# Layer with RWKV, convolution and attention branches, layer norms and feed-forward

A Trainium2 kernel in Tile, and a series of changes to it. Each change is traced through the code, then its result is given.

The kernel loads `xT`, keeps each dense operand as a high and a low F32R tile, and forms every dense product from three tensor-engine matmuls per 128-row block. Python generators emit the RWKV, convolution, attention and projection streams interleaved, and posted events such as `XC` and `XA` fix the order in which code is emitted. Tiles come from tagged pools (`t2`, `z`, `l2`, `a2` in SBUF, `d`, `fg`, `fl` in PSUM), and the framework derives slots and semaphores from reads and writes. `proj_ln` adds the projected blocks to the residual tiles, sums blocks and squares over partitions by matmuls with a ones matrix, and normalises each 260-column half. The feed-forward stage then makes 44 chunks, gates them in pairs, and feeds the output projection.

## The inputs

The reference program's inputs, by name, type and shape:

~~~text
x_prompt: float32 [1, 512, 1024]
x_sample: float32 [8, 1, 1024]
state_shift: float32 [1, 8, 1, 1792]
state_wkv: float32 [1, 8, 8, 64, 64]
state_conv: float32 [1, 8, 30, 512]
cache_swa_a: float32 [1, 8, 128, 2, 4, 64]
cache_swa_b: float32 [1, 8, 512, 2, 4, 64]
cache_swa_c: float32 [1, 8, 1024, 2, 4, 64]
state_ffn: float32 [1, 8, 2, 5632]
w_in: float32 [1, 1024, 8192]
rwkv_mu: float32 [1, 1792]
rwkv_w0: float32 [1, 512]
rwkv_w_up: float32 [1, 64, 512]
rwkv_a0: float32 [1, 512]
rwkv_a_up: float32 [1, 64, 512]
rwkv_g_up: float32 [1, 128, 512]
rwkv_k_k: float32 [1, 512]
rwkv_k_a: float32 [1, 512]
rwkv_r_k: float32 [1, 8, 64]
rwkv_ln_g: float32 [1, 512]
rwkv_ln_b: float32 [1, 512]
w_rwkv_out: float32 [1, 512, 1024]
conv_dw: float32 [1, 31, 512]
conv_dw_b: float32 [1, 512]
conv_ln_g: float32 [1, 512]
conv_ln_b: float32 [1, 512]
w_conv_out: float32 [1, 512, 1024]
w_attn_out: float32 [1, 256, 1024]
gate_b: float32 [1, 3, 1024]
w_o: float32 [1, 1024, 1024]
ln1_g: float32 [1, 1024]
ln1_b: float32 [1, 1024]
w_ffn_in: float32 [1, 1024, 5632]
ffn_dw: float32 [1, 3, 5632]
ffn_dw_b: float32 [1, 5632]
w_ffn_out: float32 [1, 2816, 1024]
ln2_g: float32 [1, 1024]
ln2_b: float32 [1, 1024]
~~~

## The kernel

This version passes the check below. Parts that the changes do not touch are left out, as marked.

~~~python
import math
from collections import deque
from contextlib import ExitStack
import numpy as np
import concourse.bass as bass
import concourse.tile as tile
from concourse import mybir
F32 = mybir.dt.float32
F32R = mybir.dt.float32r
AF = mybir.ActivationFunctionType
ALU = mybir.AluOpType
AX = mybir.AxisListType
NT = 520
HB = 260
ALPHA = 2.0 ** 0.25
EXPC = math.exp(-0.5)
LN_EPS = 1e-5
GN_EPS = 64e-5
SCALE = 0.125
NEG = -1.0e30
R_ORDER = [12, 13, 4, 5, 6, 7, 0, 1, 2, 3, 8, 9, 10, 11]
G_ORDER = [1, 2, 0]
B_ORDER = [1, 2, 0]
N_EARLY = 0
N_R = 0
Z_ORDER = (R_ORDER[:N_R] + [c for j in range(4) for c in (18 + j, 14 + j)] + R_ORDER[N_R:]
# ... lines 27 to 31 left out
_PP = [('mu', 14), ('w0', 4), ('a0', 4), ('k_k', 4), ('k_a', 4), ('r_k', 4), ('gng', 4), ('gnb', 4),
# ... lines 33 to 38 left out
NPP = _o
# ... lines 40 to 43 left out
    def add(name, a):
        full = np.zeros((128, a.shape[1]), np.float32)
        full[:a.shape[0]] = a
        out.append((name, full))
# ... lines 48 to 77 left out
    def place(lst):
        off, o = {}, 0
        for n, a in lst:
            off[n] = (o, a.shape[1])
            o += a.shape[1]
        return off, np.concatenate([a for _, a in lst], 1).astype(np.float32)
    return place(plain) + place(out)
COFF, CST, ROFF, CSR = make_consts()
NCST, NCSR = CST.shape[1], CSR.shape[1]
IN_SHAPES = {
# ... lines 88 to 90 left out
    'sffn': (128, 44, 8, 2), 'swkv': (4, 128, 512), 'kx': (10, 128, 512), 'vx': (10, 128, 512),
    'ca': (8, 128 * 512), 'cb': (8, 512 * 512), 'cc': (8, 1024 * 512),
}
OUT_SHAPES = {
    'yT': (8, 128, NT), 'o_shift': (128, 14, 9), 'o_wkvp': (128, 256), 'o_wkvs': (4, 128, 512),
    'o_convp': (4, 128, 30), 'o_convs': (4, 128, 8 * 31), 'o_ka': (2, 2, 128, 128),
    'o_kb': (2, 2, 2, 128, 512), 'o_new': (128, 18, 8),
    'o_ca': (8, 127 * 512), 'o_cb': (8, 511 * 512), 'o_cc': (8, 1024 * 512),
    'o_ffn': (128, 44, 10), 'o_ffs': (128, 44, 8, 2),
}
def build(tc, nc, I, O):
    V, S, T, G = nc.vector, nc.scalar, nc.tensor, nc.gpsimd
    st = ExitStack()
    HP = 1000000
    NZ, NF, NL, NA = 18, 24, 10, 5
    PD, PA, PG = 3, 2, 3
    LOW = 100000
    AHEAD = (0, 5, 6)
    YG = 7
    GT2 = ()
    LQ = nc.gpsimd
    YK, YI, YL, YA = 20, 50, 8, 4
    def hp(more=0):
        return tc.high_priority(HP + more)
    cp = st.enter_context(tc.tile_pool(name="cp", bufs=1))
    wp = st.enter_context(tc.tile_pool(name="wp", bufs=2))
    pool = st.enter_context(tc.tile_pool(name="pool", bufs=NF))
    ph = ExitStack()
    sp = ph.enter_context(tc.tile_pool(name="sp", bufs=2))
    pd = st.enter_context(tc.tile_pool(name="pd", bufs=PD, space=bass.MemoryType.PSUM))
    pf = st.enter_context(tc.tile_pool(name="pf", bufs=3, space=bass.MemoryType.PSUM))
    dr = st.enter_context(tc.tile_pool(name="dr", bufs=2, space=bass.MemoryType.DRAM))
    def t2(name, shape=(128, NT), dt=F32):
        return pool.tile(list(shape), dt, tag="t2", name=name)
    def z2(name, shape=(128, NT), dt=F32):
        return pool.tile(list(shape), dt, tag="z", bufs=NZ, name=name)
    def l2(name, shape=(128, NT), dt=F32):
        return pool.tile(list(shape), dt, tag="l2", bufs=NL, name=name)
    def a2(name, shape=(128, NT), dt=F32):
        return pool.tile(list(shape), dt, tag="a2", bufs=NA, name=name)
    def fg(name):
        return pf.tile([128, 512], F32, tag="fg", bufs=PG, name=name)
    def fl(name):
        return pf.tile([128, 512], F32, tag="fl", bufs=PA, name=name)
    def act(out, in_, func=AF.Copy, **kw):
        return S.activation(out, in_, func, **kw)
    def tt(out, a, b, op):
        return V.tensor_tensor(out, a, b, op=op)
    def stt(out, a, s, b, op0=ALU.mult, op1=ALU.add):
        return V.scalar_tensor_tensor(out, a, s, b, op0=op0, op1=op1)
    def ts(out, a, s1, s2, op0=ALU.mult, op1=ALU.add):
        return V.tensor_scalar(out, a, s1, s2, op0=op0, op1=op1)
    otz, xiz = t2, t2
    H1, J1, H2, J2 = (1,), range(2,8), (0,1), (7,)
    W = ''
# ... lines 146 to 153 left out
    HS = (slice(0, HB), slice(HB, NT))
    def hact(out, ps, *a, **kw):
        for h in range(2):
            act(out[:, HS[h]], ps[h], *a, **kw)
    def htt(out, ps, b):
        for h in range(2):
            tt(out[:, HS[h]], ps[h], b[:, HS[h]], ALU.mult)
    def hstt(x, a, ps):
        for h in range(2):
            stt(x[:, HS[h]], x[:, HS[h]], a, ps[h])
    x_hi = cp.tile([128, 8, NT], F32R, tag="xh", name="x_hi")
    x_lo = cp.tile([128, 8, NT], F32R, tag="xl", name="x_lo")
    pp = cp.tile([128, NPP], F32, name="pp")
    cst = cp.tile([128, NCST], F32, name="cst")
    csr = cp.tile([128, NCSR], F32R, name="csr")
    def cache_pieces():
        for nm, rows, skip, cut in (('a', 127, 1, 127), ('b', 511, 1, 73), ('c', 1024, 0, 64)):
            for b in range(8):
                for r in range(0, rows, cut):
                    yield (O['o_c' + nm][b:b + 1, r * 512:(r + cut) * 512],
                           I['c' + nm][b:b + 1, (skip + r) * 512:(skip + r + cut) * 512])
    pieces = cache_pieces()
    def cache_step(n=1):
        for _ in range(n):
            pc = next(pieces, None)
            if pc is not None:
                nc.sync.dma_start(*pc)
    nload = [0]
    def split(hi, lo, src):
        act(hi, src)
        return tt(lo, src, hi.bitcast(F32), ALU.subtract)
    def split1(alloc, name, src):
        hi = alloc(f"{name}h", dt=F32R)
        lo = alloc(f"{name}l", dt=F32R)
        split(hi, lo, src)
        return hi, lo
    def parts(key, alloc, name, src):
        return (src,) if key in W else split1(alloc, name, src)
    def wload(src, n):
        raw = wp.tile([128, 8, 128], F32, tag="raw", bufs=2, name="raw")
        with tc.issue_after(x_load.ins):
            ins = nc.sync.dma_start(raw[:, :n].rearrange("p k m -> p (k m)"), src)
        nload[0] += 1
        if nload[0] > 1 and late:
            with tc.issue_after(ins.ins):
                late.popleft()()
        elif nload[0] > 6:
            with tc.issue_after(ins.ins):
                cache_step(2 if nload[0] % 3 == 0 else 1)
        return raw
    def wsplit(raw, n, where=None):
        if where is None:
            where = [[wp.tile([128, 8, 128], F32R, tag=t, name=t) for t in ("whi", "wlo")]]
        ks, k0 = [], 0
        for hi, lo in where:
            m = min(hi.shape[1], n - k0)
            if m > 0:
                split(hi[:, :m], lo[:, :m], raw[:, k0:k0 + m])
                ks += [(hi[:, k], lo[:, k]) for k in range(m)]
            k0 += m
        return ks
    def wunit(src, n, where=None):
        with hp():
            return wsplit(wload(src, n), n, where)
    def wz(*allocs):
        return [[alloc("wz", (128, 4, 128), F32R) for _ in range(2)] for alloc in allocs]
    late = deque()
    w0 = []
    with hp():
        whi0, wlo0 = [wp.tile([128, 8, 128], F32R, tag=t, name=t) for t in ("whi", "wlo")]
        raw0 = wp.tile([128, 8, 128], F32, tag="raw", bufs=2, name="raw")
        nload[0] += 1
        for k in range(8):
            xr = t2(f"xr{k}")
            x_load = nc.sync.dma_start(xr, I['xT'][:, k, :])
            if k < 2:
# ... lines 230 to 234 left out
    def P(name, i=0, n=1):
        o = PPO[name] + i
        return pp[:, o:o + n]
    def C(name, rows=128):
        o, n = COFF[name]
        return cst[:rows, o:o + n]
    def R(name, rows=128):
        o, n = ROFF[name]
        return csr[:rows, o:o + n]
    ident = C('ident')
    XS = [(x_hi[:, k, :], x_lo[:, k, :]) for k in range(8)]
    sshift = sp.tile([128, 14, 8], F32, name="sshift", bufs=1)
    omu = sp.tile([128, 14], F32, name="omu", bufs=1)
    gbh = sp.tile([128, 24], F32, name="gbh", bufs=1)
    oma = sp.tile([128, 4], F32, name="oma", bufs=1)
    def load_pp():
        nc.sync.dma_start(pp, I['pp'])
        ts(omu, P('mu', 0, 14), -1.0, 1.0)
        V.tensor_scalar(gbh, P('gb', 0, 24), 0.5, None, op0=ALU.mult)
        ts(oma, P('k_a', 0, 4), -1.0, 1.0)
    def load_csr(o, n):
        raw = t2(f"csr{o}")[:, :n]
        nc.sync.dma_start(raw, I['csr'][:, o:o + n])
        act(csr[:, o:o + n], raw)
    lor = []
    def lora_load(l):
        raw = t2(f"lr{l}", (128, 4, 128))
        nc.sync.dma_start(raw.rearrange("p k m -> p (k m)"), I['lora'][l])
        lor.append(parts("l", lambda n, dt: t2(n, (128, 4, 128), dt), f"lw{l}", raw))
    def load_first():
        load_pp()
        nc.sync.dma_start(sshift, I['sshift'])
        if N_R:
            for l in range(3):
                lora_load(l)
# ... lines 270 to 275 left out
    epsb = cp.tile([128, 2], F32, name="epsb")
    V.memset(epsb[:, 0:1], LN_EPS)
    V.memset(epsb[:, 1:2], GN_EPS)
    last_mm, last_one, nmm, stages = [None], [None], [0], deque()
    def mm3(ps, w, X, first, last, halves):
        for i, h in enumerate(halves):
            for k, ((hi, lo), (xh, xl)) in enumerate(zip(w, X)):
                for q, (a, x) in enumerate(((hi, xh), (hi, xl), (lo, xh))):
                    with ExitStack() as es:
                        if last_mm[0] is not None:
                            es.enter_context(tc.issue_after(last_mm[0].ins))
                        nmm[0] += 1
                        if stages and nmm[0] >= NS:
                            es.enter_context(tc.issue_after(stages.popleft().ins))
                            nmm[0] = 0
                        last_mm[0] = T.matmul(ps[i], lhsT=a, rhs=x[:, HS[h]], start=first and k == 0 and q == 0,
                                              stop=last and k == len(w) - 1 and q == 2)
    def dps(n=2):
        return [pd.tile([128, 512], F32, tag="d", name="ps")[:, :HB] for h in range(n)]
    def densemm(ps, w, X, first=True, last=True, halves=(0, 1)):
        with tc.high_priority(-LOW):
            mm3(ps, w, X, first, last, halves)
    def dense(w, X):
        ps = dps()
        densemm(ps, w, X)
        return ps
    zi = [0]
    def zchunk():
        i = zi[0]
        zi[0] += 1
        w = w0 if i == 0 else wunit(I['wz'][i], 8)
        return dense(w, XS)
    def mmh(name, lhsT, X, psl=None, start=True, stop=True, rows=128):
        r = []
        if len(X) == 1:
            lhsT = lhsT.bitcast(F32)
        for h in range(2):
            p_ = fg(f"{name}{h}") if psl is None else psl[h]
            for i, x in enumerate(X):
                T.matmul(p_[:rows, :HB], lhsT=lhsT, rhs=x[:, HS[h]], start=start and i == 0,
                         stop=stop and i == len(X) - 1)
            r.append(p_)
        return r
    CY = []
    ZM, CU, qkv, mg, ks = {}, [], {}, [], []
    XR, XC, XA, XM = [], [], [], []
    OT = []
    inv = []
    last_m = [None]
    shp = sp.tile([128, 14, 9], F32, name="shp", bufs=1)
    smp = sp.tile([128, 6, 4, 8], F32, name="smp", bufs=1)
    pct = sp.tile([128, 4, 8], F32, name="pct", bufs=1)
    def rchunk(c):
        psv = zchunk()
        ze = z2(f"ze{c}")
        zm = z2(f"zm{c}")
        with hp():
            hact(ze, psv)
            hact(zm, psv, AF.Identity, scale=omu[:, c:c + 1])
        stt(zm[:, 1:512], ze[:, 0:511], P('mu', c), zm[:, 1:512])
        stt(zm[:, 512:520], sshift[:, c, :], P('mu', c), zm[:, 512:520])
        G.tensor_copy(shp[:, c, :], ze[:, 511:520])
        return zm
    def lora(l, p, X, out, *a, **kw):
        for h in range(2):
            ps = fg("lor")[:, :HB]
            wx = ((0, 0), (0, 1), (1, 0))[:2 * len(X) - 1]
            for i, (w, x) in enumerate(wx):
                T.matmul(ps, lhsT=lor[l][w][:, p, :], rhs=X[x][:, HS[h]], start=i == 0, stop=i == len(wx) - 1)
            act(out[:, HS[h]], ps, *a, **kw)
    gs, bdv = [], []
    gt2 = l2
    sqkv = sp.tile([128, 18, 8], F32, name="sqkv", bufs=1)
    stat = [sp.tile([128, 2, 4, 2, 4], F32, name=f"stat{f}", bufs=1) for f in range(2)]
    OF = [[], []]
    def tok(x, i, fam):
        return x[:, i * 128:(i + 1) * 128] if fam == 0 else x[:, i:512:4]
    def res(x, i):
        return x[:, i * 130:i * 130 + 128]
    def hact_res(out, ps):
        for h in range(2):
            act(out.rearrange("p (i n) -> p i n", i=4)[:, :, h * 65:h * 65 + 65],
                ps[h].rearrange("p (n i) -> p i n", i=4))
    def queue(mms):
        prev = None
        for mm in mms:
            with ExitStack() as es:
                if prev is not None:
                    es.enter_context(tc.issue_after(prev.ins))
                prev = mm()
        return prev
# ... lines 367 to 369 left out
        def mm(a, pr, g):
            o = a * 64
            if fam == 0:
                return lambda: T.matmul(ps[a][:, pr, lo:256], lhsT=qkv[0][0][pr][o:o + 64, i * 128:(i + 1) * 128],
                                        rhs=qkv[0][1][pr][o:o + 64, (i - 1) * 128 + lo:(i + 1) * 128],
                                        start=True, stop=True)
            return lambda: T.matmul(ps[a][:, pr, g * 128:(g + 1) * 128], lhsT=res(qkv[1 + g][0][pr], i)[o:o + 64],
                                    rhs=res(qkv[1 + g][1][pr], i)[o:o + 64], start=True, stop=True)
# ... lines 378 to 392 left out
    def values(fam, i, s, VT):
        kbs = (1,) if (fam == 0 and i == 0) else (0, 1)
        PTs = []
        for pr in range(2):
            pt = fl("pt").rearrange("p (a b c) -> p a b c", a=2, b=2)
            PT = a2("PT", (128, 2, 2, 128))
# ... lines 399 to 413 left out
    def exchange(fam, t):
        a = [stat[0][:, fam, t].rearrange("p q h -> p (q h)"),
             stat[1][32 * t:32 * t + 32, fam].rearrange("p i q h -> p i (q h)")]
        G.dma_start(a[1 - fam], a[fam])
    def family(fam, VT):
        for i in range(4):
            s = scores(fam, i)
            yield YA
            values(fam, i, s, VT(i))
            if fam == 0:
                exchange(0, i)
            yield YA
    def spread(q):
        ex = sp.tile([128, 2, 32, 2], F32, tag="ex", name="ex")
        src = smp[:, q].rearrange("p a b -> p (a b)")
        tt(ex, src[:, None, :, None].to_broadcast([128, 2, 32, 2]),
           C('pm')[:, None, None, :].to_broadcast([128, 2, 32, 2]), ALU.mult)
        ps = fl("spr")
        T.matmul(ps[:, :64], lhsT=ex.rearrange("p a b c -> p (a b c)"), rhs=C('E'), start=True, stop=True)
        return ps
    def stream_rwkv():
# ... lines 435 to 452 left out
        for p in range(4):
            g = t2(f"g{p}")
            lora(2, p, gx, g)
            gd = dr.tile([128, NT], F32, tag=f"gd{p}", bufs=1, name=f"gd{p}")
# ... lines 457 to 489 left out
        def seg(x, sb):
            return x[:, sb * 256:sb * 256 + 256].rearrange("p (s j) -> p s j", j=64)
        dX = [[dr.tile([128, 4, 512], F32, tag=f"d{i}{sb}", bufs=1, name=f"d{i}{sb}") for i in range(4)]
              for sb in range(2)]
        vd = dr.tile([128, 4, NT], F32, tag="vd", bufs=1, name="vd")
        scr = dr.tile([2, 2, 2, 16, 1024], F32, tag="scr", bufs=1, name="scr")
        scx = dr.tile([2, 2, 16, 64, 64], F32, tag="scx", bufs=1, name="scx")
        sct = dr.tile([2, 2, 16, 1024], F32, tag="sct", bufs=1, name="sct")
# ... lines 498 to 504 left out
        NB = {}
# ... lines 506 to 572 left out
        bd = dr.tile([128, NT], F32, tag="bd", bufs=1, name="bd")
        G.dma_start(bd, bsv)
        bdv.extend((bd, vd))
        nd = sp.tile([128, 32, 32], F32, tag="nd", bufs=1, name="nd")
        G.dma_start(nd.rearrange("p i j -> p (i j)"), scr.rearrange("a b s c e -> (a b s c) e"))
        xd = sp.tile([128, 32, 32], F32, tag="xd", bufs=1, name="xd")
# ... lines 579 to 601 left out
        XI = {}
        for sb in range(2):
            T1 = t2("T1", (128, 16, 32))
            X = [xiz(f"X{sb}{i}", (128, 4, 2, 64)) for i in range(2)]
# ... lines 606 to 640 left out
        L = {}
        heads = [(p, par) for p in range(4) for par in range(2)]
        def stage(k, n, ins):
            if n >= C0 and k in SG:
                stages.append(ins)
        def reload(n):
            sb, c = n // 4, n % 4
            L[n] = [t2(f"rl{i}", (128, 4, 128)) for i in range(4)]
            for x, d in zip(L[n], dX[sb]):
                LQ.dma_start(x, d[:, :, c * 128:(c + 1) * 128])
            vc = sp.tile([128, 4, 64], F32, tag="vc", name="vc")
            LQ.dma_start(vc, vd[:, :, n * 64:n * 64 + 64])
            L[n].append(vc)
        for sb in range(2):
            for c in range(4):
                first = sb == 0 and c == 0
                n = sb * 4 + c
                A_ = lambda par, p: L[n][par][:, p]
                B_ = lambda p: L[n][2][:, p]
                K_ = lambda p, i: L[n][3][:, p, i * 64:i * 64 + 64]
                X_ = lambda p: XI[sb][p // 2][:, c, p % 2, :]
# ... lines 662 to 692 left out
                qs = sp.tile([128, 256], F32, tag="qs", name="qs")
# ... lines 694 to 715 left out
                Sn = sp.tile([128, 4, 64], F32, tag="S", name="S")
# ... lines 717 to 730 left out
    def stream_gn():
# ... lines 732 to 736 left out
        for h in range(2):
            sl = slice(h * 256, 256 + h * 264)
            n = 256 + h * 8
            if h:
                yield ('w', 'o1')
                yield ('w', 'samp')
            def hl(key, name, src, rows=128):
                if key in W:
                    return (src,)
                x = [gt2(f"{name}{i}", (rows, n), F32R) for i in range(2)]
                split(x[0], x[1], src)
                return x
            def mmx(ps, lhsT, x, start=True, stop=True):
                for i, v in enumerate(x):
                    T.matmul(ps, lhsT=lhsT.bitcast(v.dtype), rhs=v, start=start and i == 0,
                             stop=stop and i == len(x) - 1)
# ... lines 753 to 783 left out
    def stream_rsamp():
        yield ('w', 'b1')
        sv = sp.tile([128, 6, 64], F32, name="sv", bufs=1)
# ... lines 787 to 791 left out
        so = sp.tile([128, 32], F32, name="so", bufs=1)
        for q in range(4):
# ... lines 794 to 796 left out
            tmp = t2(f"swt{q}", (128, 8, 64))
            def kb(i):
                return sv[:, i:i + 1, :].to_broadcast([128, 8, 64])
            sa = sp.tile([128, 8], F32, tag="sa", name="sa")
# ... lines 801 to 821 left out
    def stream_conv():
        accs = []
        cps = sp.tile([128, 4, 8], F32, name="cps", bufs=1)
        for j in range(4):
# ... lines 826 to 834 left out
            G.dma_start(O['o_convp'][j], u[:, 482:512])
            sc = l2(f"scv{j}", (128, 8, 31))
            G.dma_start(sc[:, :, 0:30], I['sconv'][:, j])
            G.tensor_copy(sc[:, :, 30], u[:, 512:520])
            G.dma_start(O['o_convs'][j], sc.rearrange("p a b -> p (a b)"))
            tmp = l2(f"sct{j}", (128, 8, 31))
            tt(tmp, sc, P('cdw', j * 31, 31)[:, None, :].to_broadcast([128, 8, 31]), ALU.mult)
            V.tensor_reduce(cps[:, j, :], tmp, axis=AX.X, op=ALU.add)
            ts(acc[:, 512:520], cps[:, j, :], 1.0, P('cdb', j))
            accs.append(acc)
        pm = [fl(f"cm{h}") for h in range(2)]
        for j in range(4):
            mmh("cm", R('ones'), parts("a", l2, f"ca{j}", accs[j]), psl=pm, start=j == 0, stop=j == 3)
        for j in range(4):
            for h in range(2):
                sl = slice(h * HB, (h + 1) * HB)
                stt(accs[j][:, sl], pm[h][:, :HB], -1.0 / 512, accs[j][:, sl])
        pv = [fl(f"cv{h}") for h in range(2)]
        for j in range(4):
            sq = l2(f"csq{j}")
            act(sq, accs[j], AF.Square)
            mmh("cv", R('ones'), parts("b", l2, f"cq{j}", sq), psl=pv, start=j == 0, stop=j == 3)
        rs = l2("crs")
        for h in range(2):
            sl = slice(h * HB, (h + 1) * HB)
            act(rs[:, sl], pv[h][:, :HB], AF.Sqrt, bias=epsb[:, 0:1], scale=1.0 / 512)
        V.reciprocal(rs, rs)
        yield 6
        for j in range(4):
            y = accs[j]
            tt(y, y, rs, ALU.mult)
            act(y, y, AF.Silu, scale=P('clg', j), bias=P('clb', j))
            XC.append(split1(l2, f"c{j}", y))
        yield ('p', 'XC')
    def stream_attn():
# ... lines 870 to 873 left out
        VB = {}
        def vb(i):
            if i not in VB:
                ps = fl("vt")
                for g in range(2):
                    for p in range(2):
                        T.transpose(ps[:, g * 256 + p * 128:g * 256 + p * 128 + 128],
                                    res(qkv[1 + g][2][p], i), ident)
                VB[i] = a2(f"vb{i}", (128, 2, 256))
                act(VB[i], ps.rearrange("p (a b) -> p a b", a=2))
            return lambda kb, hd: VB[i][:, kb, hd * 64:hd * 64 + 64]
# ... lines 885 to 889 left out
        VA = []
# ... lines 891 to 901 left out
        for f in range(2):
            m, l = stat[f][:, :, :, 0], stat[f][:, :, :, 1]
            mx = sp.tile([128, 4, 4], F32, tag="mx", name="mx")
            e = sp.tile([128, 2, 4, 4], F32, tag="me", name="me")
# ... lines 906 to 925 left out
    def stream_asamp():
        yield ('w', 'q0')
        srq = sp.tile([128, 3, 64], F32, name="srq", bufs=1)
        srk = sp.tile([128, 6, 64], F32, name="srk", bufs=1)
        for q in range(9):
            ex = sp.tile([128, 4, 16, 2], F32, tag="ex", name="ex")
# ... lines 932 to 937 left out
        scr_ = sp.tile([128, 83], F32, name="scr_", bufs=1)
# ... lines 939 to 945 left out
        tmp3 = sp.tile([128, 3, 64], F32, name="tmp3", bufs=1)
# ... lines 947 to 949 left out
        sml = sp.tile([128, 4], F32, name="sml", bufs=1)
# ... lines 951 to 953 left out
        mxr = sp.tile([1, 2, 128], F32, name="mxr", bufs=1)
# ... lines 955 to 964 left out
        osum = sp.tile([128, 64], F32, name="osum", bufs=1)
        tt(tmp3, srk[:, 3:6, :], scr_[:, 80:83, None].to_broadcast([128, 3, 64]), ALU.mult)
        V.tensor_reduce(osum, tmp3.rearrange("p a b -> p b a"), axis=AX.X, op=ALU.add)
        for i in range(10):
# ... lines 969 to 972 left out
            os2 = sp.tile([128, 64], F32, tag="os2", name="os2")
# ... lines 974 to 983 left out
    def stream_dense():
# ... lines 985 to 1005 left out
        def group(g):
            kinds = []
            qkv[g] = kinds
            for t in range(3):
                prs = []
                kinds.append(prs)
                for p in range(2):
                    psv = zchunk()
                    x = z2(f"qkv{g}{t}{p}")
                    sq = sqkv[:, t * 6 + g * 2 + p, :]
                    if g == 0:
                        with hp():
                            hact(x, psv)
                        G.tensor_copy(sq, x[:, 512:520])
                        if t:
                            G.dma_start(O['o_ka'][t - 1, p], x[:, 384:512])
                    else:
                        with hp():
                            hact_res(x, psv)
                        xi = x.rearrange("p (i n) -> p i n", i=4)
                        G.tensor_copy(sq.rearrange("p (n i) -> p i n", i=4), xi[:, :, 128:130])
                        if t:
                            G.dma_start(O['o_kb'][g - 1, t - 1, p].rearrange("p (i n) -> p i n", i=4), xi[:, :, 0:128])
                    prs.append(x)
                    yield 5.4
            yield ('p', f'q{g}')
        def gate(br, j):
            psv = zchunk()
            gt = (t2 if br == B_ORDER[0] and j in GT2 else z2)(f"gt{br}{j}")
            with hp():
                hact(gt, psv, AF.Tanh, scale=0.5, bias=gbh[:, br * 8 + j:br * 8 + j + 1])
            return gt
        outs = {2: ('wat', XA, 2, 'XA'), 1: ('wcv', XC, 4, 'XC'), 0: ('wrw', XR, 4, 'XR')}
        def branch(i, js, na):
            br = B_ORDER[i]
            wn, X, n, ev = outs[br]
            ahead = []
            for j in js[:na]:
                ahead.append(gate(br, j))
                yield 6.5
            yield ('w', ev)
            for j in js:
                gt = ahead[j] if j < len(ahead) else gate(br, j)
                w = wunit(I[wn][j], n)
                pb = dense(w, X)
                if i == 0:
# ... lines 1052 to 1072 left out
    def run(streams):
        streams, off = zip(*streams)
        clock = [0.0] * len(streams)
        waits = [None] * len(streams)
        posted = {}
        live = set(range(len(streams)))
        while live:
            ok = [i for i in live if waits[i] is None or waits[i] in posted]
            i = min(ok, key=lambda n: (max(clock[n], posted.get(waits[n], 0.0)), n))
            if waits[i] is not None:
                clock[i] = max(clock[i], posted[waits[i]])
                waits[i] = None
# ... lines 1085 to 1101 left out
    rp = st.enter_context(tc.tile_pool(name="rp", bufs=1))
    def proj_ln(units, X, nF, nA, nE, gate, nG, wq, wm, res, lg, lb, out, l2):
        def ones(ps, x, first, last):
            for i, v in enumerate(x):
                ins = T.matmul(ps[:, :HB], lhsT=R('ones'), rhs=v, start=first and i == 0, stop=last and i == 1)
            return ins
        def add(ps, src, whole, first, last, name):
            if whole:
                return T.matmul(ps[:, :HB], lhsT=R('ones').bitcast(F32), rhs=src, start=first, stop=last)
            d = [l2(f"{name}{i}", (128, HB), F32R) for i in range(2)]
            last_dve[0] = split(d[0], d[1], src)
            return ones(ps, d, first, last)
        us = {}
        def product(j, halves):
            if j not in us:
                us[j] = units(j)
            ps = dps(len(halves))
            for i, (w, k0) in enumerate(us[j]):
                with ExitStack() as es:
                    if behind:
                        skip[0] -= 1
                        if skip[0] < 0:
                            es.enter_context(tc.issue_after(behind.pop().ins))
                    densemm(ps, w, X[k0:k0 + len(w)], i == 0, i == len(us[j]) - 1, halves)
            return ps
        behind, skip = [], [nG]
        cn, s1, s2 = {}, {}, {}
        def head(h, js, sa, ps):
            for j in js:
                y = res[j][:, HS[h]]
                if ps is None:
                    p_ = product(j, (h,))[0]
                else:
                    p_ = ps[h]
                with hp(4000 - 1000 * h):
                    stt(y, y, ALPHA, p_)
                with hp(3000 - 1000 * h):
                    add(sa, y, (h, j) in wm, j == 0, j == nA - 1, "lr")
        def shift(h, sa):
            with hp(3000 - 1000 * h):
                cn[h] = l2("cn", (128, HB))
                act(cn[h], sa[:, :HB], AF.Copy, scale=-1.0 / (128 * nA))
                s1[h], s2[h] = fl(f"ld{h}"), fg(f"lv{h}")
                for j in range(nE, 8):
                    y = res[j][:, HS[h]]
                    stt(y, y, ALPHA, cn[h])
            with hp(2000 - 1000 * h):
                for j in range(nA):
                    y = res[j][:, HS[h]]
                    tt(y, y, cn[h], ALU.add)
                    sq = l2("lsq", (128, HB))
                    act(sq, y, AF.Square)
                    add(s2[h], sq, (h, j) in wq, j == 0, False, "lq")
        def tail(h):
            for j in range(nA, 8):
                p_ = product(j, (h,))[0]
                y = res[j][:, HS[h]]
                with hp(4000 - 1000 * h):
                    if j < nE:
                        stt(y, y, ALPHA, p_)
                        last_dve[0] = tt(y, y, cn[h], ALU.add)
                    else:
                        last_dve[0] = tt(y, y, p_, ALU.add)
                with hp(3500 - 1000 * h):
                    sq = l2("lsq", (128, HB))
                    act(sq, y, AF.Square)
                    add(s2[h], sq, (h, j) in wq, False, j == 7, "lq")
                    last_one[0] = add(s1[h], y, (h, j) in wm, j == nA, j == 7, "lr")
        rs, rc = {}, {}
        def rstd(h):
            with hp(6000 - 1000 * h):
                m2 = l2("lm2", (128, HB))
                rs[h] = rsd = l2("lrs", (128, HB))
                act(m2, s1[h][:, :HB], AF.Square, scale=1.0 / 1024)
                stt(rsd, s2[h][:, :HB], 1.0 / 1024, m2, ALU.mult, ALU.subtract)
                act(rsd, rsd, AF.Sqrt, bias=epsb[:, 0:1])
                rc[h] = V.reciprocal(rsd, rsd)
                for j in range(nS):
                    y = res[j][:, HS[h]]
                    stt(y, s1[h][:, :HB], -1.0 / 1024, y)
        def finish(h, js, after=None):
            with hp(6000 - 1000 * h):
                for j in js:
                    y = res[j][:, HS[h]]
                    if j >= nS:
                        with tc.issue_after(rc[h].ins):
                            stt(y, s1[h][:, :HB], -1.0 / 1024, y)
                    with ExitStack() as es:
                        if after is not None:
                            es.enter_context(tc.issue_after(after.ins))
                        rc[h] = stt(y, y, P(lg, j), rs[h], ALU.mult, ALU.mult)
                    act(y, y, AF.Identity, bias=P(lb, j))
                    out(j, h, y)
        last_dve = [None]
        if nF:
            sa = [fl(f"lm{h}") for h in range(2)]
            for j in range(nF):
                ps = product(j, (0, 1))
                for h in range(2):
                    head(h, (j,), sa[h], ps)
            for h in range(2):
                shift(h, sa[h])
            tail(0)
            behind.append(last_one[0])
            rstd(0)
            finish(0, range(gate))
            tail(1)
            finish(0, range(gate, 8), last_dve[0])
            rstd(1)
            finish(1, range(8))
        else:
            for h in range(2):
                sa = fl(f"lm{h}")
                head(h, range(nA), sa, None)
                shift(h, sa)
                tail(h)
                rstd(h)
                finish(h, range(8))
    rr = []
    for j in range(8):
        xr = rp.tile([128, NT], F32, name=f"r{j}")
        G.dma_start(xr, I['xT'][:, j, :])
        rr.append(xr)
    h_hi = cp.tile([128, 8, NT], F32R, tag="xh", name="h_hi")
    h_lo = cp.tile([128, 8, NT], F32R, tag="xl", name="h_lo")
    XH = [(h_hi[:, j, :], h_lo[:, j, :]) for j in range(8)]
    def ln1_out(j, h, y):
        split(h_hi[:, j, HS[h]], h_lo[:, j, HS[h]], y)
    def wo_unit(j):
        q = j - nF1
        where = wz(z2, z2) if 2 <= q < 6 else wz(t2, t2) if q == 6 else wz(a2, a2) if q == 7 else None
        with ExitStack() as es:
            if j:
                es.enter_context(tc.issue_after(last_m[0].ins))
            return [(wunit(I['wo'][j], 8, where), 0)]
    proj_ln(wo_unit, XM, nF1, nF1 or 4, nE1, 8, nG1, wq1, wm1, rr, 'l1g', 'l1b', ln1_out, l2)
    sff = rp.tile([128, 44, 8, 2], F32, name="sff")
    nc.sync.dma_start(sff, I['sffn'])
    nc.sync.dma_start(O['o_ffs'], sff)
    sfs = rp.tile([128, 44, 8], F32, name="sfs")
    nu = rp.tile([128, 44, 10], F32, name="nu")
    fw = P('fdw', 0, 132).rearrange("p (c k) -> p c k", k=3)
    stmp = t2("stmp", (128, 44, 8))
    tt(stmp, sff[:, :, :, 0], fw[:, :, 0:1].to_broadcast([128, 44, 8]), ALU.mult)
    tt(sfs, sff[:, :, :, 1], fw[:, :, 1:2].to_broadcast([128, 44, 8]), ALU.mult)
    tt(sfs, sfs, stmp, ALU.add)
    XF = []
    ft = [t2] * NF + [a2] * NA + [l2] * NL + [z2] * (44 - NF - NL - NA)
    FT = [(ft[i], ft[43 - i]) for i in range(22)]
    def ffn_taps(c, u, y):
        G.tensor_copy(nu[:, c, :], u[:, 510:520])
        tt(y[:, 512:520], y[:, 512:520], sfs[:, c, :], ALU.add)
        stt(y[:, 1:512], u[:, 0:511], P('fdw', c * 3 + 1), y[:, 1:512])
        stt(y[:, 2:512], u[:, 0:510], P('fdw', c * 3 + 0), y[:, 2:512])
    def ffn_evac(c, u, y, ps, halves):
        with hp():
            for h, p_ in zip(halves, ps):
                act(u[:, HS[h]], p_)
            for h, p_ in zip(halves, ps):
                act(y[:, HS[h]], p_, AF.Identity, scale=P('fdw', c * 3 + 2), bias=P('fdb', c))
    early = []
    for i in range(NH):
        early.append((wunit(I['wfi'][i], 8, (wz(t2, a2) if i > 3 else wz(z2, z2)) if i >= 2 else None), z2("fu"), z2("fy")))
    for h in range(2):
        for i in range(NH):
            w, u, y = early[i]
            ps = dps(1)
            with ExitStack() as es:
                if h == 0 and i >= NG:
                    es.enter_context(tc.issue_after(last_one[0].ins))
                densemm(ps, w, XH, halves=(h,))
            ffn_evac(i // 2 + 22 * (i % 2), u, y, ps, (h,))
    def ffn_chunk(c, i):
        if i < NH:
            _, u, y = early[i]
        else:
            u, y = z2("fu"), z2("fy")
            ffn_evac(c, u, y, dense(wunit(I['wfi'][i], 8), XH), (0, 1))
        ffn_taps(c, u, y)
        return y
    for i in range(22):
        yg = ffn_chunk(i, 2 * i)
        act(yg, yg, AF.Silu)
        yu = ffn_chunk(22 + i, 2 * i + 1)
        tt(yg, yg, yu, ALU.mult)
        hi, lo = [t(f"f{i}", dt=F32R) for t in FT[i]]
        split(hi, lo, yg)
        XF.append((hi, lo))
    nc.sync.dma_start(O['o_ffn'], nu)
    wb = [cp.tile([128, 4, 8, 128], F32R, tag=t, name=f"w{t}") for t in ("xh", "xl")]
    def fo_units(j):
        r = []
        for i, (k0, n) in enumerate(((0, 8), (8, 8), (16, 6))):
            q = 3 * j + i - 20
            r.append((wunit(I['wfo'][j][:, k0 * 128:(k0 + n) * 128], n,
                            [[wb[0][:, q], wb[1][:, q]]] if q >= 0 else None), k0))
        return r
    def ln2_out(j, h, y):
        nc.sync.dma_start(O['yT'][j][:, HS[h]], y)
# ... lines 1301 to 1308 left out
    def wt(w):
        k, n = w.shape[0] // 128, w.shape[1] // 128
        return w.reshape(k, 128, n, 128).transpose(2, 1, 0, 3)
# ... lines 1312 to 1322 left out
    def col(v):
        return v.reshape(-1, 128).T
# ... lines 1325 to 1354 left out
def unpack(o):
    y = o['yT'].reshape(1024, NT).T
    y_p, y_s = y[None, :512], y[512:, None]
    sh = o['o_shift'].transpose(2, 1, 0).reshape(9, 1792)
# ... lines 1359 to 1361 left out
    cp_ = o['o_convp'].transpose(2, 0, 1).reshape(1, 1, 30, 512)
    cs = o['o_convs'].reshape(4, 128, 8, 31)[..., 1:].transpose(2, 3, 0, 1).reshape(1, 8, 30, 512)
    new = o['o_new'].reshape(2, 64, 3, 3, 2, 8)[:, :, 1:].transpose(3, 5, 2, 4, 0, 1).reshape(3, 8, 1, 2, 4, 64)
    def heads(a):
        n = a.shape[-1]
        return a.reshape(2, 2, 2, 64, n).transpose(4, 0, 1, 2, 3).reshape(1, 1, n, 2, 4, 64)
    ap = heads(o['o_ka'])
    kb = o['o_kb'].reshape(2, 2, 2, 128, 4, 128).swapaxes(4, 5).reshape(2, 2, 2, 128, 512)
    bp, cpr = heads(kb[0]), heads(kb[1])
    sam = [np.concatenate([o['o_c' + n].reshape(8, r, 2, 4, 64), new[i]], 1)[None]
           for i, (n, r) in enumerate((('a', 127), ('b', 511), ('c', 1024)))]
    nu = o['o_ffn'].transpose(2, 1, 0).reshape(10, 5632)
    fp = nu[None, None, 0:2]
    s1 = o['o_ffs'][..., 1].transpose(2, 1, 0).reshape(8, 1, 5632)
    fs = np.concatenate([s1, nu[2:, None]], 1)[None]
    res = (y_p, y_s, sh_p, sh_s, wp, ws, cp_, cs, ap, sam[0], bp, sam[1], cpr, sam[2], fp, fs)
    return tuple(np.ascontiguousarray(a) for a in res)
def kernel(**inputs):
    import concourse.bacc as _bacc
    from concourse.bass_utils import run_bass_kernel_spmd as _run
    packed = pack(inputs)
    nc = _bacc.Bacc("TRN2", target_bir_lowering=False, num_devices=1)
    arrays, ins, outs = {}, {}, {}
    for name, shape in IN_SHAPES.items():
# ... lines 1386 to 1388 left out
        ins[name] = nc.dram_tensor(f"in_{name}_dram", shape, F32, kind="ExternalInput").ap()
    for i, (name, shape) in enumerate(OUT_SHAPES.items()):
        outs[name] = nc.dram_tensor(f"out_{i}_dram", shape, F32, kind="ExternalOutput").ap()
# ... lines 1392 to 1396 left out
~~~

## The check

Each version is built for the chip and then run in the instruction-level simulator with its race detector on. The run must end, and the outputs must be finite and agree with the reference within bounds. A version can fail by a data race (a PSUM bank conflict among them), a semaphore race, a deadlock, NaN or inf, wrong values, a read of memory that it has not written, or a refusal by the build. The simulator fills memory that was never written with NaN and refuses most reads of bytes that still belong to an earlier tile. Tile gives a tile its slot at its first write; tiles of one tag take their slots in the order in which the code first writes them, while other ready work may be reordered; a deadlock over slots is found when the kernel is built.

## Change 1, to the kernel above

~~~diff
--- before.py
+++ after.py
@@ -298,6 +298,34 @@
     def dense(w, X):
         ps = dps()
         densemm(ps, w, X)
+        return ps
+    def dense_form(form, w, X):
+        if isinstance(form, int):
+            bank = [pd.tile([128, 512], F32, tag="d", name="ps") for h in range(2)]
+            ps = [bank[0][:, :HB], bank[1][:, form - HB:form]]
+            out, cut, order = [ps[0], bank[1][:, :form]], [slice(0, HB), slice(2 * HB - form, 2 * HB)], None
+        else:
+            ps = out = dps()
+            cut = HS
+        last = len(w) - 1
+        with tc.high_priority(-LOW):
+            for k, ((hi, lo), (xh, xl)) in enumerate(zip(w, X)):
+                for q, (a, x) in enumerate(((hi, xh), (hi, xl), (lo, xh))):
+                    if form == "rows":
+                        parts_ = [(h, slice(64 * r, 64 * r + 64), slice(0, 128)) for h, r in ((0, 0), (1, 1), (1, 0), (0, 1))]
+                    elif form == "cols":
+                        parts_ = [(h, slice(0, 128), slice(64 * c, 64 * c + 64)) for h in range(2) for c in range(2)]
+                    else:
+                        parts_ = [(h, slice(0, 128), slice(0, 128)) for h in range(2)]
+                    for h, r, c in parts_:
+                        with ExitStack() as es:
+                            if last_mm[0] is not None:
+                                es.enter_context(tc.issue_after(last_mm[0].ins))
+                            nmm[0] += 1
+                            e = form == "rows"
+                            last_mm[0] = T.matmul(out[h][c], lhsT=a[r, c], rhs=x[r, cut[h]],
+                                                  start=k == 0 and q == 0 and (not e or r.start == 64 * h),
+                                                  stop=k == last and q == 2 and (not e or r.start != 64 * h))
         return ps
     zi = [0]
     def zchunk():
@@ -843,8 +871,11 @@
             ts(acc[:, 512:520], cps[:, j, :], 1.0, P('cdb', j))
             accs.append(acc)
         pm = [fl(f"cm{h}") for h in range(2)]
-        for j in range(4):
-            mmh("cm", R('ones'), parts("a", l2, f"ca{j}", accs[j]), psl=pm, start=j == 0, stop=j == 3)
+        cs = l2("cs")
+        tt(cs, accs[0], accs[1], ALU.add)
+        tt(cs, cs, accs[2], ALU.add)
+        tt(cs, cs, accs[3], ALU.add)
+        mmh("cm", R('ones'), parts("a", l2, "ca", cs), psl=pm)
         for j in range(4):
             for h in range(2):
                 sl = slice(h * HB, (h + 1) * HB)
@@ -853,7 +884,11 @@
         for j in range(4):
             sq = l2(f"csq{j}")
             act(sq, accs[j], AF.Square)
-            mmh("cv", R('ones'), parts("b", l2, f"cq{j}", sq), psl=pv, start=j == 0, stop=j == 3)
+            if j:
+                tt(cq, cq, sq, ALU.add)
+            else:
+                cq = sq
+        mmh("cv", R('ones'), parts("b", l2, "cq", cq), psl=pv)
         rs = l2("crs")
         for h in range(2):
             sl = slice(h * HB, (h + 1) * HB)
@@ -1111,6 +1146,15 @@
             d = [l2(f"{name}{i}", (128, HB), F32R) for i in range(2)]
             last_dve[0] = split(d[0], d[1], src)
             return ones(ps, d, first, last)
+        sums = {}
+        def into(key, src, own):
+            if key not in sums:
+                sums[key] = [src, own]
+                return
+            x, mine = sums[key]
+            if not mine:
+                sums[key] = [l2("ls", (128, HB)), True]
+            last_dve[0] = tt(sums[key][0], x, src, ALU.add)
         us = {}
         def product(j, halves):
             if j not in us:
@@ -1136,7 +1180,9 @@
                 with hp(4000 - 1000 * h):
                     stt(y, y, ALPHA, p_)
                 with hp(3000 - 1000 * h):
-                    add(sa, y, (h, j) in wm, j == 0, j == nA - 1, "lr")
+                    into(("a", h), y, False)
+                    if j == nA - 1:
+                        add(sa, sums["a", h][0], (h, j) in wm, True, True, "lr")
         def shift(h, sa):
             with hp(3000 - 1000 * h):
                 cn[h] = l2("cn", (128, HB))
@@ -1151,7 +1197,7 @@
                     tt(y, y, cn[h], ALU.add)
                     sq = l2("lsq", (128, HB))
                     act(sq, y, AF.Square)
-                    add(s2[h], sq, (h, j) in wq, j == 0, False, "lq")
+                    into(("q", h), sq, True)
         def tail(h):
             for j in range(nA, 8):
                 p_ = product(j, (h,))[0]
@@ -1165,8 +1211,15 @@
                 with hp(3500 - 1000 * h):
                     sq = l2("lsq", (128, HB))
                     act(sq, y, AF.Square)
-                    add(s2[h], sq, (h, j) in wq, False, j == 7, "lq")
-                    last_one[0] = add(s1[h], y, (h, j) in wm, j == nA, j == 7, "lr")
+                    if j < 7:
+                        into(("q", h), sq, True)
+                        into(("y", h), y, False)
+                    if j == 6:
+                        add(s2[h], sums["q", h][0], (h, j) in wq, True, False, "lq")
+                        add(s1[h], sums["y", h][0], (h, j) in wm, True, False, "lr")
+                    if j == 7:
+                        add(s2[h], sq, (h, j) in wq, False, True, "lq")
+                        last_one[0] = add(s1[h], y, (h, j) in wm, False, True, "lr")
         rs, rc = {}, {}
         def rstd(h):
             with hp(6000 - 1000 * h):
@@ -1276,7 +1329,9 @@
             _, u, y = early[i]
         else:
             u, y = z2("fu"), z2("fy")
-            ffn_evac(c, u, y, dense(wunit(I['wfi'][i], 8), XH), (0, 1))
+            form = {8: 512, 9: "rows", 10: 384}.get(i)
+            w = wunit(I['wfi'][i], 8)
+            ffn_evac(c, u, y, dense(w, XH) if form is None else dense_form(form, w, XH), (0, 1))
         ffn_taps(c, u, y)
         return y
     for i in range(22):
~~~

The change sums blocks elementwise before the ones-matmuls in `stream_conv` and `proj_ln`, and computes three FFN chunks through a new `dense_form` with overlapping column ranges or 64-row halves. Two things are to be checked: whether the "rows" matmuls into each bank start once, accumulate both row halves and never collide, and whether the `l2` slots cover the sums held open in `proj_ln`.

`ffn_chunk` picks `"rows"` for `i` = 9. For each `k` and `q`, `parts_` issues four 64-row matmuls, `(0, 0), (1, 1), (1, 0), (0, 1)` as bank and row half. `start` needs `r.start == 64 * h`, so bank 0 starts with rows 0-63 and bank 1 with rows 64-127. The other half adds with `start=False` and carries the final `stop`. Each bank starts once and sums both halves.

The second and third matmuls are adjacent, both write `out[1]`, and read weights at partitions 64 and 0, which are different row tiles. `tc.issue_after(last_mm[0].ins)` fixes only their issue order, and no semaphore wait stands between them. The Trainium skill's PSUM page says that different row tiles cannot access one bank at once and that software must synchronise them. At `k` = 0, `q` = 0 the two writes to `out[1]` collide, on the chip too.

The `l2` tag has ten slots. Two `cn`, two square sums, one `ls` and two split pairs make nine, so the sums fit; the collision remains.

Verdict: it fails with a data race.

Result: the version failed with a data race.

~~~text
PsumBankConflict: PSUM bank conflict (core 0): PE WRITE(ps_9183) and the earlier PE WRITE(ps_9183) both use PSUM bank 1, partitions 0-31, and nothing orders them: the earlier instruction is PE instruction #5466 and engine PE is only synchronized with PE instructions through #5464. PSUM collision: two Tensor Engine matmuls from different row tiles (stationary operands at SBUF partitions 64 and 0, tiling mode 64x128) write the same PSUM bank quadrant (partitions 0-127 and 0-127) without ordering. The PE array runs different row tiles of one tiling mode concurrently; on trn2 this is NRT error 1004 (PSUM_COLLISION) at 4 or more fp32 columns per matmul and silently wrong sums at 1-2 columns. Order the two with a semaphore wait, or put them on different banks. (neuron-cc's scheduler fences such pairs, in a pass concourse does not run; Tile serializes the accesses to each PSUM bank.)
[cut]
~~~

## Change 2, to the kernel above

This one passes the check and is taken as given; some later changes start from it.

~~~diff
--- before.py
+++ after.py
@@ -1111,6 +1111,15 @@
             d = [l2(f"{name}{i}", (128, HB), F32R) for i in range(2)]
             last_dve[0] = split(d[0], d[1], src)
             return ones(ps, d, first, last)
+        sums = {}
+        def into(key, src, own):
+            if key not in sums:
+                sums[key] = [src, own]
+                return
+            x, mine = sums[key]
+            if not mine:
+                sums[key] = [l2("ls", (128, HB)), True]
+            last_dve[0] = tt(sums[key][0], x, src, ALU.add)
         us = {}
         def product(j, halves):
             if j not in us:
~~~

## Change 3, on top of change 2

~~~diff
--- before.py
+++ after.py
@@ -105,7 +105,7 @@
     NZ, NF, NL, NA = 18, 24, 10, 5
     PD, PA, PG = 3, 2, 3
     LOW = 100000
-    AHEAD = (0, 5, 6)
+    AHEAD = (0, 5, 8)
     YG = 7
     GT2 = ()
     LQ = nc.gpsimd
@@ -178,7 +178,7 @@
             pc = next(pieces, None)
             if pc is not None:
                 nc.sync.dma_start(*pc)
-    nload = [0]
+    nload, last_split, quiet = [0], [None], [False]
     def split(hi, lo, src):
         act(hi, src)
         return tt(lo, src, hi.bitcast(F32), ALU.subtract)
@@ -199,7 +199,7 @@
                 late.popleft()()
         elif nload[0] > 6:
             with tc.issue_after(ins.ins):
-                cache_step(2 if nload[0] % 3 == 0 else 1)
+                cache_step(0 if quiet[0] else 3 if nload[0] % 4 == 0 else 1)
         return raw
     def wsplit(raw, n, where=None):
         if where is None:
@@ -208,7 +208,7 @@
         for hi, lo in where:
             m = min(hi.shape[1], n - k0)
             if m > 0:
-                split(hi[:, :m], lo[:, :m], raw[:, k0:k0 + m])
+                last_split[0] = split(hi[:, :m], lo[:, :m], raw[:, k0:k0 + m])
                 ks += [(hi[:, k], lo[:, k]) for k in range(m)]
             k0 += m
         return ks
@@ -843,8 +843,11 @@
             ts(acc[:, 512:520], cps[:, j, :], 1.0, P('cdb', j))
             accs.append(acc)
         pm = [fl(f"cm{h}") for h in range(2)]
-        for j in range(4):
-            mmh("cm", R('ones'), parts("a", l2, f"ca{j}", accs[j]), psl=pm, start=j == 0, stop=j == 3)
+        cs = l2("cs")
+        tt(cs, accs[0], accs[1], ALU.add)
+        tt(cs, cs, accs[2], ALU.add)
+        tt(cs, cs, accs[3], ALU.add)
+        mmh("cm", R('ones'), parts("a", l2, "ca", cs), psl=pm)
         for j in range(4):
             for h in range(2):
                 sl = slice(h * HB, (h + 1) * HB)
@@ -853,7 +856,11 @@
         for j in range(4):
             sq = l2(f"csq{j}")
             act(sq, accs[j], AF.Square)
-            mmh("cv", R('ones'), parts("b", l2, f"cq{j}", sq), psl=pv, start=j == 0, stop=j == 3)
+            if j:
+                tt(cq, cq, sq, ALU.add)
+            else:
+                cq = sq
+        mmh("cv", R('ones'), parts("b", l2, "cq", cq), psl=pv)
         rs = l2("crs")
         for h in range(2):
             sl = slice(h * HB, (h + 1) * HB)
@@ -1031,7 +1038,7 @@
             yield ('p', f'q{g}')
         def gate(br, j):
             psv = zchunk()
-            gt = (t2 if br == B_ORDER[0] and j in GT2 else z2)(f"gt{br}{j}")
+            gt = (a2 if br == B_ORDER[2] and 6 <= j < AHEAD[2] else z2)(f"gt{br}{j}")
             with hp():
                 hact(gt, psv, AF.Tanh, scale=0.5, bias=gbh[:, br * 8 + j:br * 8 + j + 1])
             return gt
@@ -1119,7 +1126,7 @@
             x, mine = sums[key]
             if not mine:
                 sums[key] = [l2("ls", (128, HB)), True]
-            last_dve[0] = tt(sums[key][0], x, src, ALU.add)
+            G.tensor_tensor(sums[key][0], x, src, op=ALU.add)
         us = {}
         def product(j, halves):
             if j not in us:
@@ -1145,7 +1152,9 @@
                 with hp(4000 - 1000 * h):
                     stt(y, y, ALPHA, p_)
                 with hp(3000 - 1000 * h):
-                    add(sa, y, (h, j) in wm, j == 0, j == nA - 1, "lr")
+                    into(("a", h), y, False)
+                    if j == nA - 1:
+                        add(sa, sums["a", h][0], (h, j) in wm, True, True, "lr")
         def shift(h, sa):
             with hp(3000 - 1000 * h):
                 cn[h] = l2("cn", (128, HB))
@@ -1154,13 +1163,17 @@
                 for j in range(nE, 8):
                     y = res[j][:, HS[h]]
                     stt(y, y, ALPHA, cn[h])
-            with hp(2000 - 1000 * h):
+        def shift_first(h):
+            with ExitStack() as es:
+                es.enter_context(hp(2000 - 1000 * h))
+                if h and nA > 1:
+                    es.enter_context(tc.issue_after(last_split[0].ins))
                 for j in range(nA):
                     y = res[j][:, HS[h]]
                     tt(y, y, cn[h], ALU.add)
                     sq = l2("lsq", (128, HB))
                     act(sq, y, AF.Square)
-                    add(s2[h], sq, (h, j) in wq, j == 0, False, "lq")
+                    into(("q", h), sq, True)
         def tail(h):
             for j in range(nA, 8):
                 p_ = product(j, (h,))[0]
@@ -1174,8 +1187,15 @@
                 with hp(3500 - 1000 * h):
                     sq = l2("lsq", (128, HB))
                     act(sq, y, AF.Square)
-                    add(s2[h], sq, (h, j) in wq, False, j == 7, "lq")
-                    last_one[0] = add(s1[h], y, (h, j) in wm, j == nA, j == 7, "lr")
+                    if j < 7:
+                        into(("q", h), sq, True)
+                        into(("y", h), y, False)
+                    if j == 6:
+                        add(s2[h], sums["q", h][0], (h, j) in wq, True, False, "lq")
+                        add(s1[h], sums["y", h][0], (h, j) in wm, True, False, "lr")
+                    if j == 7:
+                        add(s1[h], y, (h, j) in wm, False, True, "lr")
+                        last_one[0] = add(s2[h], sq, (h, j) in wq, False, True, "lq")
         rs, rc = {}, {}
         def rstd(h):
             with hp(6000 - 1000 * h):
@@ -1210,7 +1230,9 @@
                     head(h, (j,), sa[h], ps)
             for h in range(2):
                 shift(h, sa[h])
+            shift_first(0)
             tail(0)
+            shift_first(1)
             behind.append(last_one[0])
             rstd(0)
             finish(0, range(gate))
@@ -1223,14 +1245,15 @@
                 sa = fl(f"lm{h}")
                 head(h, range(nA), sa, None)
                 shift(h, sa)
+                shift_first(h)
                 tail(h)
                 rstd(h)
                 finish(h, range(8))
     rr = []
     for j in range(8):
-        xr = rp.tile([128, NT], F32, name=f"r{j}")
-        G.dma_start(xr, I['xT'][:, j, :])
-        rr.append(xr)
+        rr.append(rp.tile([128, NT], F32, name=f"r{j}"))
+        if j in (0, 1, 7):
+            G.dma_start(rr[j], I['xT'][:, j, :])
     h_hi = cp.tile([128, 8, NT], F32R, tag="xh", name="h_hi")
     h_lo = cp.tile([128, 8, NT], F32R, tag="xl", name="h_lo")
     XH = [(h_hi[:, j, :], h_lo[:, j, :]) for j in range(8)]
@@ -1239,6 +1262,7 @@
     def wo_unit(j):
         q = j - nF1
         where = wz(z2, z2) if 2 <= q < 6 else wz(t2, t2) if q == 6 else wz(a2, a2) if q == 7 else None
+        quiet[0] = True
         with ExitStack() as es:
             if j:
                 es.enter_context(tc.issue_after(last_m[0].ins))
~~~

The change sums layer-norm blocks on GpSimd before the ones-matmuls, moves centering into `shift_first`, computes two more gates ahead, and alters the cache-copy pacing and the `rr` loads. Two things are to be checked: whether the two gates placed in `a2` get slots without a circular wait, and whether every `rr` tile is written before `proj_ln` reads it.

`gate` takes `a2` for `B_ORDER[2]`, which is branch 0, and `j` = 6 and 7: two of `NA` = 5 slots. Branch 0 stands last in `B_ORDER`, behind the branch that waits for `XA`, so the attention tiles `PT` and `vb{i}` come earlier. The `a2` tiles that `wz(t2, a2)` takes for the feed-forward weights come later, and the products that release the gates need none of them. No circle closes.

The `rr` loop now issues `G.dma_start(rr[j], ...)` only for `j in (0, 1, 7)`. `wo_unit` loads weights and `ln1_out` writes `h_hi` and `h_lo`, so `rr[2]` to `rr[6]` have no writer before `proj_ln`. There the first touch of a block is `stt(y, y, ALPHA, p_)` in `head` or `tail`, or `stt(y, y, ALPHA, cn[h])` in `shift`, each with `y` as input. For blocks 2 to 6 that instruction reads bytes that the tile has not written, which are NaN or still belong to an earlier tile. A chip would add garbage as the residual.

`quiet[0] = True` is also never cleared in the printed lines, so later loads call `cache_step(0)`. Any cache copy so skipped would show only in finished outputs, and the read of an unloaded `rr` tile stops the run first.

Verdict: it reads memory that it has not written, or goes out of bounds.

Result: the version read memory that it had not written, or went out of bounds.

~~~text
RuntimeError: Attempt to read data for sbuf tensor r2_7809 (id: 805) accessed memory that's potentially conflicting with
  - nd_2992 (line 576, 
~~~

## Change 4, on top of change 2

~~~diff
--- before.py
+++ after.py
@@ -105,7 +105,7 @@
     NZ, NF, NL, NA = 18, 24, 10, 5
     PD, PA, PG = 3, 2, 3
     LOW = 100000
-    AHEAD = (0, 5, 6)
+    AHEAD = (0, 5, 8)
     YG = 7
     GT2 = ()
     LQ = nc.gpsimd
@@ -178,7 +178,7 @@
             pc = next(pieces, None)
             if pc is not None:
                 nc.sync.dma_start(*pc)
-    nload = [0]
+    nload, last_split, quiet = [0], [None], [False]
     def split(hi, lo, src):
         act(hi, src)
         return tt(lo, src, hi.bitcast(F32), ALU.subtract)
@@ -199,7 +199,7 @@
                 late.popleft()()
         elif nload[0] > 6:
             with tc.issue_after(ins.ins):
-                cache_step(2 if nload[0] % 3 == 0 else 1)
+                cache_step(0 if quiet[0] else 3 if nload[0] % 4 == 0 else 1)
         return raw
     def wsplit(raw, n, where=None):
         if where is None:
@@ -208,7 +208,7 @@
         for hi, lo in where:
             m = min(hi.shape[1], n - k0)
             if m > 0:
-                split(hi[:, :m], lo[:, :m], raw[:, k0:k0 + m])
+                last_split[0] = split(hi[:, :m], lo[:, :m], raw[:, k0:k0 + m])
                 ks += [(hi[:, k], lo[:, k]) for k in range(m)]
             k0 += m
         return ks
@@ -843,8 +843,11 @@
             ts(acc[:, 512:520], cps[:, j, :], 1.0, P('cdb', j))
             accs.append(acc)
         pm = [fl(f"cm{h}") for h in range(2)]
-        for j in range(4):
-            mmh("cm", R('ones'), parts("a", l2, f"ca{j}", accs[j]), psl=pm, start=j == 0, stop=j == 3)
+        cs = l2("cs")
+        tt(cs, accs[0], accs[1], ALU.add)
+        tt(cs, cs, accs[2], ALU.add)
+        tt(cs, cs, accs[3], ALU.add)
+        mmh("cm", R('ones'), parts("a", l2, "ca", cs), psl=pm)
         for j in range(4):
             for h in range(2):
                 sl = slice(h * HB, (h + 1) * HB)
@@ -853,7 +856,11 @@
         for j in range(4):
             sq = l2(f"csq{j}")
             act(sq, accs[j], AF.Square)
-            mmh("cv", R('ones'), parts("b", l2, f"cq{j}", sq), psl=pv, start=j == 0, stop=j == 3)
+            if j:
+                tt(cq, cq, sq, ALU.add)
+            else:
+                cq = sq
+        mmh("cv", R('ones'), parts("b", l2, "cq", cq), psl=pv)
         rs = l2("crs")
         for h in range(2):
             sl = slice(h * HB, (h + 1) * HB)
@@ -1031,7 +1038,7 @@
             yield ('p', f'q{g}')
         def gate(br, j):
             psv = zchunk()
-            gt = (t2 if br == B_ORDER[0] and j in GT2 else z2)(f"gt{br}{j}")
+            gt = (a2 if br == B_ORDER[2] and 6 <= j < AHEAD[2] else z2)(f"gt{br}{j}")
             with hp():
                 hact(gt, psv, AF.Tanh, scale=0.5, bias=gbh[:, br * 8 + j:br * 8 + j + 1])
             return gt
@@ -1119,7 +1126,7 @@
             x, mine = sums[key]
             if not mine:
                 sums[key] = [l2("ls", (128, HB)), True]
-            last_dve[0] = tt(sums[key][0], x, src, ALU.add)
+            G.tensor_tensor(sums[key][0], x, src, op=ALU.add)
         us = {}
         def product(j, halves):
             if j not in us:
@@ -1145,7 +1152,9 @@
                 with hp(4000 - 1000 * h):
                     stt(y, y, ALPHA, p_)
                 with hp(3000 - 1000 * h):
-                    add(sa, y, (h, j) in wm, j == 0, j == nA - 1, "lr")
+                    into(("a", h), y, False)
+                    if j == nA - 1:
+                        add(sa, sums["a", h][0], (h, j) in wm, True, True, "lr")
         def shift(h, sa):
             with hp(3000 - 1000 * h):
                 cn[h] = l2("cn", (128, HB))
@@ -1154,13 +1163,17 @@
                 for j in range(nE, 8):
                     y = res[j][:, HS[h]]
                     stt(y, y, ALPHA, cn[h])
-            with hp(2000 - 1000 * h):
+        def shift_first(h):
+            with ExitStack() as es:
+                es.enter_context(hp(2000 - 1000 * h))
+                if h and nA > 1:
+                    es.enter_context(tc.issue_after(last_split[0].ins))
                 for j in range(nA):
                     y = res[j][:, HS[h]]
                     tt(y, y, cn[h], ALU.add)
                     sq = l2("lsq", (128, HB))
                     act(sq, y, AF.Square)
-                    add(s2[h], sq, (h, j) in wq, j == 0, False, "lq")
+                    into(("q", h), sq, True)
         def tail(h):
             for j in range(nA, 8):
                 p_ = product(j, (h,))[0]
@@ -1174,8 +1187,15 @@
                 with hp(3500 - 1000 * h):
                     sq = l2("lsq", (128, HB))
                     act(sq, y, AF.Square)
-                    add(s2[h], sq, (h, j) in wq, False, j == 7, "lq")
-                    last_one[0] = add(s1[h], y, (h, j) in wm, j == nA, j == 7, "lr")
+                    if j < 7:
+                        into(("q", h), sq, True)
+                        into(("y", h), y, False)
+                    if j == 6:
+                        add(s2[h], sums["q", h][0], (h, j) in wq, True, False, "lq")
+                        add(s1[h], sums["y", h][0], (h, j) in wm, True, False, "lr")
+                    if j == 7:
+                        add(s1[h], y, (h, j) in wm, False, True, "lr")
+                        last_one[0] = add(s2[h], sq, (h, j) in wq, False, True, "lq")
         rs, rc = {}, {}
         def rstd(h):
             with hp(6000 - 1000 * h):
~~~

The change sums layer-norm and conv blocks before the ones-matmuls, using GpSimd in `into`, moves the first blocks' centering and squaring into `shift_first`, and computes two more gates ahead in `a2`. Two things are to be checked: whether the centering and squares of blocks below `nA` are emitted for each half before `tail`, and whether the `a2` slots admit those gates without a circular wait.

In the version it starts from, `shift` ends with a loop over `range(nA)` that adds `cn[h]` to each block, squares it and sends the square to `s2[h]`. The diff puts those lines under `def shift_first(h):`. The closing part of `proj_ln` calls `head`, `shift`, `tail`, `rstd` and `finish`; no line calls `shift_first`, so neither half gets that work.

`tail` squares only `range(nA, 8)`, so `s2[h]` lacks the squares of `nA` blocks out of eight while `rstd` still scales by `1.0 / 1024`. Blocks below `nA` keep their own mean although the later blocks have `cn[h]` added, and `s1[h]` leaves the first blocks out on the premise that they sum to zero. Mean and variance are both wrong, though finite. `finish` passes them through `ln1_out` into `XH`, hence into `nu` and `yT`.

The gates 6 and 7 of branch 0 use two of five `a2` slots. Their releasing products need none of the later `a2` tiles, so no circular wait arises. The token outputs and the feed-forward state are wrong.

Verdict: it gives wrong values.

Result: the version gave wrong values.

~~~text
output 0 (1, 512, 1024): relative error 1.001e+00 (under 2e-2 is asked for); farthest at (0, 342, 126): 9.00905990600586 for 4.4000959396362305
output 1 (8, 1, 1024): relative error 9.837e-01 (under 2e-2 is asked for); farthest at (0, 0, 515): 8.154359817504883 for 3.7657206058502197
output 2 (1, 1, 1, 1792): relative error 5.930e-07 (under 2e-2 is asked for); farthest at (0, 0, 0, 1206): 3.7716357707977295 for 3.771639585494995
output 3 (1, 8, 1, 1792): relative error 4.387e-07 (under 2e-2 is asked for); farthest at (0, 5, 0, 1036): -2.475224733352661 for -2.475221872329712
output 4 (1, 1, 8, 64, 64): relative error 5.603e-06 (under 2e-2 is asked for); farthest at (0, 0, 1, 7, 18): 5.666617393493652 for 5.666693210601807
[cut]
~~~

## Change 5, on top of change 2

~~~diff
--- before.py
+++ after.py
@@ -843,8 +843,11 @@
             ts(acc[:, 512:520], cps[:, j, :], 1.0, P('cdb', j))
             accs.append(acc)
         pm = [fl(f"cm{h}") for h in range(2)]
-        for j in range(4):
-            mmh("cm", R('ones'), parts("a", l2, f"ca{j}", accs[j]), psl=pm, start=j == 0, stop=j == 3)
+        cs = l2("cs")
+        tt(cs, accs[0], accs[1], ALU.add)
+        tt(cs, cs, accs[2], ALU.add)
+        tt(cs, cs, accs[3], ALU.add)
+        mmh("cm", R('ones'), parts("a", l2, "ca", cs), psl=pm)
         for j in range(4):
             for h in range(2):
                 sl = slice(h * HB, (h + 1) * HB)
@@ -1145,7 +1148,9 @@
                 with hp(4000 - 1000 * h):
                     stt(y, y, ALPHA, p_)
                 with hp(3000 - 1000 * h):
-                    add(sa, y, (h, j) in wm, j == 0, j == nA - 1, "lr")
+                    into(("a", h), y, False)
+                    if j == nA - 1:
+                        add(sa, sums["a", h][0], (h, j) in wm, True, True, "lr")
         def shift(h, sa):
             with hp(3000 - 1000 * h):
                 cn[h] = l2("cn", (128, HB))
~~~

The change adds the four conv accumulators, and the first `nA` residual blocks in `head`, elementwise so that one ones-matmul group per half replaces one per block. Two things are to be checked: whether `sums["a", h][0]` holds all `nA` blocks, unmodified by `shift`, when `add` reads it, and whether the `l2` slots suffice for `cs`, `ls` and their splits alongside the tiles already live.

`head` calls `into(("a", h), y, False)` after `stt(y, y, ALPHA, p_)` of each block. Block 0 is only recorded; block 1 takes the tile `ls` and writes the sum of both; later blocks add in place. `add` stands behind `if j == nA - 1:`, after that block's `into`, and the key separates the halves, so all `nA` blocks are in. `shift` alters blocks only through `cn[h]`, which is computed from `sa`, which the ones-matmuls on this sum fill. The sum is therefore read first, even if `nA` is 1 and it is block 0 itself. `True, True` opens and closes the group in one `add`.

`l2` has `NL` = 10 slots. In `stream_conv` four `accs`, `cs` and one split pair make at most seven, below the nine that the closing loop needs with six finished `XC` tiles, `accs[3]` and its pair. In `proj_ln` at most one `ls` and one pair per half make at most six, eight with both `cn`. The last readers of those six are the subtraction in `split` and the ones-matmuls, and `cn[h]` is last read by vector operations; none needs an `l2` tile beyond the eight. The slots suffice.

Verdict: it passes the check.

Result: the version passed the check.

## Change 6, on top of change 5

~~~diff
--- before.py
+++ after.py
@@ -1165,7 +1165,7 @@
                     tt(y, y, cn[h], ALU.add)
                     sq = l2("lsq", (128, HB))
                     act(sq, y, AF.Square)
-                    add(s2[h], sq, (h, j) in wq, j == 0, False, "lq")
+                    into(("q", h), sq, True)
         def tail(h):
             for j in range(nA, 8):
                 p_ = product(j, (h,))[0]
@@ -1179,8 +1179,15 @@
                 with hp(3500 - 1000 * h):
                     sq = l2("lsq", (128, HB))
                     act(sq, y, AF.Square)
-                    add(s2[h], sq, (h, j) in wq, False, j == 7, "lq")
-                    last_one[0] = add(s1[h], y, (h, j) in wm, j == nA, j == 7, "lr")
+                    if j < 7:
+                        into(("q", h), sq, True)
+                        into(("y", h), y, False)
+                    if j == 6:
+                        add(s2[h], sums["q", h][0], (h, j) in wq, True, False, "lq")
+                        add(s1[h], sums["y", h][0], (h, j) in wm, True, False, "lr")
+                    if j == 7:
+                        add(s2[h], sq, (h, j) in wq, False, True, "lq")
+                        last_one[0] = add(s1[h], y, (h, j) in wm, False, True, "lr")
         rs, rc = {}, {}
         def rstd(h):
             with hp(6000 - 1000 * h):
~~~

The change accumulates the squares and the later residual blocks elementwise through `into`, leaving ones-matmuls into `s2` and `s1` only at blocks 6 and 7. Two things are to be checked: whether the `l2` slots cover the `lsq` and `ls` sums held from `shift` through `tail` for both halves, and whether blocks 6 and 7 together count each square and block exactly once.

`into(("q", h), sq, True)` keeps block 0's `lsq` and adds later squares into it, so each later `lsq` up to block 6 is freed at once. `("y", h)` first records a residual block and takes one `ls` at its second. With both `shift` calls ahead of `tail(0)`, two `cn` and two square sums are held, then one `ls`; block 6 adds two split pairs. That is nine of `NL` = 10, with one left for a passing `lsq`. In `tail(1)`, `cn[1]`, one square sum, one `ls` and `rs[0]` make four, since half 1 of blocks 6 and 7 goes through `whole` without a split. `rs[0]` is counted as held through all of `tail(1)`; every other hold ends in work needing no `l2` tile beyond those counted.

`shift` squares blocks 0 to `nA` - 1 and `tail` blocks `nA` to 6, all into `("q", h)` before the `j == 6` test. There `add(..., True, False, "lq")` opens `s2[h]` with seven squares, and block 7 closes it with its own.

`s1[h]` likewise takes blocks `nA` to 6 once, then block 7. The first `nA` blocks were centred by `cn[h]` and sum to zero. A block recorded under `("y", h)` changes afterwards only in `rstd` and `finish`, which use `s1[h]`, so each term counts once.

Verdict: it passes the check.

Result: the version passed the check.
